# A change to a kernel

A Trainium2 kernel in raw Bass. Each change is traced through the code before it is run; then its result is given, and at the end why.

## The inputs

From the reference program:

~~~python
D_MODEL = 1024
BATCH = 1
SEQ = 256
DEPTH = 2
HEAD_DIM = 64
ROT_DIM = HEAD_DIM // 4
ROPE_THETA = 500000.0
NORM_EPS = 1e-6
Q_BLOCK = 128
D_FF = 2816
NEG_INF = -1e30
A_GROUPS = 4
A_CHUNK = 128
A_WIDTH = A_GROUPS * HEAD_DIM
B_HEADS = 12
B_KV_HEADS = 3
B_WIDTH = B_HEADS * HEAD_DIM
B_KV_WIDTH = B_KV_HEADS * HEAD_DIM
CMP_LEN = 32
CMP_STRIDE = 16
CMP_HIDDEN = 256
SLC_BLOCK = 64
SLC_TOPN = 8
WINDOW = 512
N_BRANCH = 3
FORCE_SCORE = 1e4
C_HEADS = 8
C_WIDTH = C_HEADS * HEAD_DIM
IDX_HEADS = 4
IDX_DIM = 32
IDX_ROT = IDX_DIM // 4
DSA_TOPK = 256
D_HEADS = 8
D_WIDTH = D_HEADS * HEAD_DIM
MOBA_BLOCK = 256
MOBA_TOPK = 3
EVEN_SPLITS = (2 * A_WIDTH, B_WIDTH) + (B_KV_WIDTH,) * 6 + (B_HEADS * N_BRANCH,)
ODD_SPLITS = (C_WIDTH, HEAD_DIM, HEAD_DIM, IDX_HEADS * IDX_DIM, IDX_DIM, IDX_HEADS, D_WIDTH, D_WIDTH, D_WIDTH)
EVEN_IN = sum(EVEN_SPLITS)
ODD_IN = sum(ODD_SPLITS)
MIX_OUT = A_WIDTH + B_WIDTH
N_EVEN = (DEPTH + 1) // 2
N_ODD = DEPTH // 2
RWKV_HEADS = 8
def setup_inputs(seed=0):
    out = dict(first_inputs(seed))
    for name, value in second_inputs(seed + 1).items():
        if name != "x":
            out[name + "_2"] = value
    return out
def setup_inputs(seed=0):
    import zlib
    import numpy as np
    out = dict(_drawn_inputs(seed))
    spreads = {}
    factors = {'rwkv_ln_g_2': 4.416,
     'rwkv_ln_b_2': 2.934,
     'vres_b_2': 81.53,
     'mla_q_norm_g_2': 8.0,
     'mla_kv_norm_g_2': 5.687,
     'mla_qk_norm_q_2': 8.0,
     'mla_qk_norm_k_2': 8.0,
     'gdn_norm_g_2': 3.225,
     'vres_mu_2': 8.0,
     'vres_down_2': 4.417,
     'vres_up_2': 4.374,
     'ple_norm_g_2': 2.668}
    for name, (base, spread) in spreads.items():
        noise = np.random.default_rng([zlib.crc32(name.encode()), seed]).standard_normal(out[name].shape)
        drawn = base * np.exp(spread * noise) if base else spread * noise
        out[name] = jnp.asarray(drawn.astype(out[name].dtype))
    for name, factor in factors.items():
        out[name] = (out[name] * factor).astype(out[name].dtype)
    return out
~~~

## The kernel

This version passes the check below. Parts that the changes do not touch are left out, as marked.

~~~python
from collections import namedtuple
from contextlib import ExitStack
import numpy as np
import concourse.bass as bass
from concourse import mybir
F32 = mybir.dt.float32
BF16 = mybir.dt.bfloat16
I32 = mybir.dt.int32
U32 = mybir.dt.uint32
ALU = mybir.AluOpType
ACT = mybir.ActivationFunctionType
AX = mybir.AxisListType.X
P = 128
S = 256
# ... lines 15 to 19 left out
GROUP = 256
# ... lines 21 to 138 left out
NE, QUAD, BLOCK, ROUNDS, GROUPS = 8, 4, 32, 3, 14
# ... lines 140 to 153 left out
    for at, (group, kind, i) in enumerate(mixture_units()):
# ... lines 155 to 217 left out
        self.before = None
# ... lines 219 to 233 left out
        self.arena = sb("arena", self.arena_size)
        self.even_weights = self.arena[:, self.arena_size - EVEN_WEIGHTS:self.arena_size]
        self.psum = self.ctx.enter_context(nc.psum_tensor("psum", [P, 8, BANK], F32))
# ... lines 237 to 242 left out
        self.ident = self.const("ident")
# ... lines 244 to 272 left out
        self.prog = prog
# ... lines 274 to 284 left out
    def semaphore(self, name):
        s = self.ctx.enter_context(self.prog.nc.semaphore(f"{name}_{self.number}"))
        self.sems.append(s)
        return s
# ... lines 289 to 292 left out
        self.prog.before = self
# ... lines 294 to 302 left out
    def __init__(self, prog, at=0):
        self.prog, self.at = prog, at
    def take(self, *shape, align=1):
        n = int(np.prod(shape))
        assert self.at + n <= self.prog.arena_size, ("arena", self.at, n, self.prog.arena_size)
        v = self.prog.arena[:, self.at:self.at + n]
        self.at += n
        if len(shape) == 1:
            return v
        names = "abcd"[:len(shape)]
        kw = {names[i]: shape[i] for i in range(len(shape) - 1)}
        return v.rearrange(f"p ({' '.join(names)}) -> p {' '.join(names)}", **kw)
# ... lines 315 to 318 left out
        self.prog, self.pieces = prog, pieces
# ... lines 320 to 336 left out
def chunk_weights(prog, flat, widths, places, kt=KT):
# ... lines 338 to 356 left out
def transposes(prog, sources, dst, width=P, gains=None):
# ... lines 358 to 390 left out
    def __init__(self, prog, ph, xn, gain, scaled=True, rows=None, rstd=None):
        self.prog, self.xn, self.gain, self.scaled = prog, xn, gain, scaled
        self.rows, self.rstd = (prog.x, prog.rstd) if rows is None else (rows, rstd)
        self.piece_scaled, self.turned = ph.semaphore("piece_scaled"), ph.semaphore("turned")
        self.turned_by = [ph.semaphore("xT_by_scalar"), ph.semaphore("xT_by_vector")]
    def on_tensor(self, pe):
        prog = self.prog
# ... lines 398 to 411 left out
        prog = self.prog
# ... lines 413 to 426 left out
        prog = self.prog
# ... lines 428 to 434 left out
    def __init__(self, prog, ph, junk, order=None):
        self.prog, self.junk = prog, junk
# ... lines 437 to 440 left out
        prog = self.prog
# ... lines 442 to 451 left out
        prog = self.prog
# ... lines 453 to 459 left out
        self.prog, self.junk, self.order, self.gain, self.rows = prog, junk, order, gain, rows
# ... lines 461 to 464 left out
        prog = self.prog
# ... lines 466 to 485 left out
        prog = self.prog
# ... lines 487 to 501 left out
        last = pe.transpose(prog.psum[:, bank, k * P:(k + 1) * P], prog.x[:, b, n * BANK + k * P:n * BANK + (k + 1) * P], prog.ident)
# ... lines 503 to 508 left out
    def __init__(self, prog, ph, junk, gain, banks, norm=True):
        self.prog, self.junk, self.gain, self.banks, self.norm = prog, junk, gain, banks, norm
        self.added, self.squared = ph.semaphore("added"), ph.semaphore("squared")
        self.turned, self.copied = ph.semaphore("first_rows_turned"), ph.semaphore("first_rows_copied")
# ... lines 513 to 516 left out
        prog = self.prog
# ... lines 518 to 528 left out
class Entry:
    def __init__(self, prog, ph, junk, gain, banks, blocks=LAST_ROWS, norm=True):
        self.prog, self.junk, self.gain, self.banks, self.blocks, self.norm = prog, junk, gain, banks, blocks, norm
        self.turned, self.copied = ph.semaphore("rows_turned"), ph.semaphore("rows_copied")
# ... lines 533 to 540 left out
    def on_vector(self, dve):
        for i, ((b, n), bank) in enumerate(zip(self.blocks, self.banks)):
            dve.wait_ge(self.turned, i + 1)
            to, of = self.prog.xT[:, 4 * n:4 * n + 4, b * P:(b + 1) * P], self.prog.psum[:, bank, :].rearrange("p (k t) -> p k t", k=4)
            if self.gain is None:
                dve.tensor_copy(to, of).then_inc(self.copied, 1)
            else:
                dve.tensor_tensor(to, of, spread(self.gain[:, 4 * n:4 * n + 4].unsqueeze(2), 4, P), ALU.mult).then_inc(self.copied, 1)
# ... lines 549 to 556 left out
        prog = self.prog
# ... lines 558 to 575 left out
def feed_forward(prog, weights, gain, factor=1.0, after=(), side=None, loads=None, meanwhile=None, fresh=False, exit_gain=None, then="rows", last_norm=None):
    total, psum, ring = FF_PAIRS, prog.psum, prog.ring
    mem = Arena(prog)
# ... lines 579 to 583 left out
    hT = mem.take(total, 8, P)
    temps_at = mem.at
    u2, v, first_gate, gate1, p1 = (mem.take(GROUP) for _ in range(5))
    up, silu = mem.take(2, GROUP), mem.take(2, GROUP)
    p1_wide, u2_wide, v_wide = (Arena(prog, temps_at + i * BANK).take(BANK) for i in range(3))
    for part in (side, meanwhile):
# ... lines 590 to 613 left out
    with prog.phase() as ph:
        made, turned, acc_made, pair_used = (ph.semaphore(n) for n in ("made", "hidden_turned", "acc_made", "pair_used"))
# ... lines 616 to 624 left out
        for part in (side, meanwhile):
# ... lines 626 to 651 left out
        def _(pe):
# ... lines 653 to 686 left out
            def turn(c):
                pe.wait_ge(posted, posted_at(c, "hidden0"))
                if c:
                    pe.wait_ge(copied, c)
                for t in range(2):
                    for i in range(2):
                        last = pe.transpose(psum[:, TURN_BANK, (2 * t + i) * P:(2 * t + i + 1) * P], up[:, i, t * P:(t + 1) * P],
                                            prog.ident)
                last.then_inc(turned, 1)
# ... lines 696 to 713 left out
            prog.wait_load(pe, "ident")
# ... lines 715 to 742 left out
        def _(act):
            def copy_turned(c):
                act.wait_ge(turned, c + 1)
                act.activation(hT[:, c, 0:4, :].rearrange("p j t -> p (j t)"), psum[:, TURN_BANK, :], ACT.Copy).then_inc(copied, 1)
# ... lines 747 to 751 left out
            for c in range(total):
                act.wait_ge(made, made_at(c, "P1"))
                act.activation(p1, psum[:, UP_BANK["P1"], 0:GROUP], ACT.Copy).then_inc(p1_copied, 1)
                if c:
                    copy_turned(c - 1)
                    act.wait_ge(made, made_at(c, "P2"))
                    act.activation(silu[:, 0, :], psum[:, UP_BANK["P2"], 0:GROUP], ACT.Silu, scale=prog.rstd[:, 0:1]).then_inc(silu_ready, 1)
                else:
                    act.wait_ge(first_posted, 1)
                    act.wait_ge(entry.ready, 1)
                    act.activation(silu[:, 0, :], first_gate, ACT.Silu, scale=prog.rstd[:, 0:1]).then_inc(silu_ready, 1)
                act.wait_ge(posted, posted_at(c, "gate1"))
                act.activation(silu[:, 1, :], gate1, ACT.Silu, scale=prog.rstd[:, 1:2]).then_inc(silu_ready, 1)
# ... lines 765 to 772 left out
            act.activation(p1_wide, psum[:, DOWN_BANK["P1"], :], ACT.Copy).then_inc(p1_copied, 1)
# ... lines 774 to 779 left out
        def _(dve):
# ... lines 781 to 854 left out
            def finish(c):
# ... lines 856 to 858 left out
                dve.scalar_tensor_tensor(up[:, 1, :], up[:, 1, :], prog.rstd[:, 1:2], silu[:, 1, :], ALU.mult, ALU.mult).then_inc(posted, 1)
# ... lines 860 to 862 left out
                dve.scalar_tensor_tensor(up[:, 0, :], up[:, 0, :], prog.rstd[:, 0:1], silu[:, 0, :], ALU.mult, ALU.mult).then_inc(posted, 1)
# ... lines 864 to 935 left out
        turned, bank_full = ph.semaphore("turned"), ph.semaphore("bank_full")
# ... lines 937 to 987 left out
def attention(prog, groups, mem):
# ... lines 989 to 993 left out
    psum = prog.psum
# ... lines 995 to 1000 left out
    with prog.phase() as ph:
        scores, shifted, least_ready, probs, turned, product, taken, inverse, added = (
            ph.semaphore(n) for n in ("scores", "shifted", "least_ready", "probs", "turned", "product", "taken", "inverse",
                                      "added"))
# ... lines 1005 to 1009 left out
        def _(pe):
# ... lines 1011 to 1027 left out
            def turn(i, g):
                pe.wait_ge(probs, i + 1)
                t = t_of(i, g)
                for x in range(2):
                    if i:
                        pe.wait_ge(turned_copied[x], i)
                    for j in range(g.half):
                        for c in range(g.blocks):
                            at = (j * g.blocks + c) * P
                            last = pe.transpose(psum[0:g.keys, 4 + x, at:at + P],
                                                t[:, x * g.half + j, c * P:c * P + g.keys], prog.ident)
                    last.then_inc(turned, 1)
# ... lines 1040 to 1060 left out
        def _(dve):
# ... lines 1062 to 1076 left out
            def back(i, g):
# ... lines 1078 to 1087 left out
                for branch, (out, add) in enumerate(g.outs):
                    by = g.by_branch(inv)[:, :, branch, :]
                    dve.tensor_tensor(product_of(i, g, tmp[i % 2], branch) if add else out,
                                      product_of(i, g, psum[:, 6 + i % 2, :], branch),
                                      spread(by.unsqueeze(3), *by.shape[1:], HD), ALU.mult).then_inc(taken, 1)
# ... lines 1093 to 1111 left out
        def _(act):
            def copies(i, g):
                for x in range(1 if g.count == 8 else 2):
# ... lines 1115 to 1118 left out
                    act.activation(pT_sb[i % 2][0:g.keys, x, 0:n], psum[0:g.keys, 4 + x, 0:n], ACT.Copy).then_inc(turned_copied[x], 1)
# ... lines 1120 to 1141 left out
def causal_groups(prog, heads, mask, out):
    groups = []
# ... lines 1144 to 1154 left out
        self.prog = prog
        n1, n2 = prog.const_at["freq"][1], prog.const_at["freq2"][1]
        self.n1, self.n = n1, n1 + n2
        prog.cos = prog.rope[:, 0:TB * self.n].rearrange("p (b f) -> p b f", b=TB)
        prog.sin = prog.rope[:, TB * self.n:2 * TB * self.n].rearrange("p (b f) -> p b f", b=TB)
# ... lines 1160 to 1165 left out
        prog, pos, angle, turns, r, wrapped, n, n1 = self.prog, self.pos, self.angle, self.turns, self.r, self.wrapped, self.n, self.n1
# ... lines 1167 to 1221 left out
def even_mixer(prog, w_in, w_out, w_next, exit_gain):
# ... lines 1223 to 1227 left out
    mem = Arena(prog)
# ... lines 1229 to 1238 left out
    sums, hidden = mem.take(S), mem.take(2, P)
# ... lines 1240 to 1249 left out
    psum = prog.psum
# ... lines 1251 to 1253 left out
    with prog.phase() as ph:
        bank_full, z_scalar, z_vector = ph.semaphore("bank_full"), ph.semaphore("z_by_scalar"), ph.semaphore("z_by_vector")
        doubled, unturned, rotated = ph.semaphore("doubled"), ph.semaphore("plain_copied"), ph.semaphore("rotated")
        turned = ph.semaphore("tiles_turned")
# ... lines 1258 to 1278 left out
        def _(pe):
# ... lines 1280 to 1296 left out
            def turn(bank, sources):
                for i, source in enumerate(sources):
                    for b in range(TB):
                        last = pe.transpose(psum[:, bank, i * S + b * P:i * S + (b + 1) * P], source(b), prog.ident)
                last.then_inc(turned, 1)
            def turn_sums():
                pe.wait_ge(sums_copied, 1)
                for t in range(2):
                    last = pe.transpose(psum[:, 5, t * P:(t + 1) * P], sums[:, t * P:(t + 1) * P], prog.ident)
# ... lines 1306 to 1313 left out
            for f in range(3):
                turn(4 + f, (tile(2 * f), tile(2 * f + 1)))
# ... lines 1316 to 1327 left out
            for t in range(2):
                last = pe.matmul(psum[:, 4, 0:NG * NC], w2k[:, t, :], hidden[:, t, 0:NG * NC], start=(t == 0), stop=(t == 1))
            last.then_inc(made, 1)
            for g in range(NG):
                for t in range(2):
                    last = pe.matmul(psum[0:NC, 5, g * HD:(g + 1) * HD], hidden[:, t, HD + g * NC:HD + (g + 1) * NC],
# ... lines 1334 to 1344 left out
            for i in range(2):
                pe.wait_ge(copied, i + 1)
                turn(4 + i, [lambda b, t=t: rot[:, b, 3 * i * HD + t * HD:3 * i * HD + t * HD + P] for t in range(2)])
            for i, p in enumerate((5, 0)):
                pe.wait_ge(gated_out, 4 * (i + 1))
                turn(6 + i, (lambda b: raw_pair(b, p), lambda b: rot_pair(b, p)))
# ... lines 1351 to 1354 left out
            for p in range(1, 5):
                f = 6 + p
                pe.wait_ge(turned_by[f % 2], (f - 4) // 2 + 1)
                turn(4 + (p - 1), (lambda b: raw_pair(b, p), lambda b: rot_pair(b, p)))
# ... lines 1359 to 1367 left out
        def _(act):
            def fill(f):
                act.wait_ge(turned, f + 1)
                act.activation(fill_to(f), psum[:, fill_bank(f), :], ACT.Copy, scale=-SCORE_SCALE if f >= 5 else 1.0)\
# ... lines 1372 to 1375 left out
            act.activation(z[:, 0, 0:512].rearrange("p (x n) -> p x n", x=2)[:, :, 0:192],
                           proj(0, 0)[:, 0:384].rearrange("p (x n) -> p x n", x=2), ACT.Copy, scale=prog.rstd[:, 0:1])
            act.activation(z[:, 0, Q5:Q5 + P], proj(0, 0)[:, 384:512], ACT.Copy, scale=prog.rstd[:, 0:1]).then_inc(z_scalar, 1)
# ... lines 1379 to 1390 left out
            act.activation(z[:, 0, KPOS:KPOS + 512], proj(2, 0), ACT.Copy, scale=prog.rstd[:, 0:1]).then_inc(z_scalar, 1)
# ... lines 1392 to 1394 left out
            act.activation(sums, psum[:, 4, 0:S], ACT.Copy).then_inc(sums_copied, 1)
            act.wait_ge(bank_full, 7)
            act.activation(z[:, 0, KPOS + 512:KPOS + 1024], proj(3, 0), ACT.Copy, scale=prog.rstd[:, 0:1]).then_inc(z_scalar, 1)
            act.wait_ge(sums_turned, 1)
            act.activation(hidden.rearrange("p t n -> p (t n)"), psum[:, 5, 0:S], ACT.Gelu_apprx_tanh).then_inc(hid, 1)
# ... lines 1400 to 1402 left out
            act.activation(z[:, 0, VS:VS + 420], proj(4, 0), ACT.Copy, scale=prog.rstd[:, 0:1]).then_inc(z_scalar, 1)
            act.activation(prog.warm, prog.ident[:, 0:1], ACT.Sigmoid)
# ... lines 1405 to 1511 left out
    groups = []
    head_out = lambda b, first, n: o[:, b, 256:256 + NH * HD].rearrange("p (x h d) -> p x h d", x=2, d=HD)[:, :, first:first + n, :]
    gate_of = lambda b: gates[:, b, :].rearrange("p (x h n) -> p x n h", x=2, n=3)
    for b in range(TB):
# ... lines 1516 to 1525 left out
        for p in (0, 3):
            groups.append(Group([[compressed(x, p + j) for j in range(3)] for x in range(2)], [(head_out(b, p, 3), False)],
                                hide=prog.const("cmp_hide")[:, b * NC:(b + 1) * NC], gate=gate_of(b)[:, :, 0:1, p:p + 3]))
        for p in (0, 2, 4):
            for branches in ((0, 1),) if b == 0 else ((0,), (1,)):
                groups.append(Group([[plain(i, x, p + j) for i in branches for j in range(2)] for x in range(2)],
                                    [(head_out(b, p, 2), True) for i in branches], mask=causal_mask(prog, b),
                                    gate=gate_of(b)[:, :, 1 + branches[0]:2 + branches[-1], p:p + 2]))
    attention(prog, groups, Arena(prog, mem.at))
    mem = Arena(prog)
    add_projection(prog, w_out, o, mem.take(KT, S), mem.take(2, BANK), exit_gain)
def odd_mixer(prog, w_in, w_out, w_next, exit_gain):
    NH, NI, ID, TOP = 8, 4, 32, 64
    QI, KI, WI, KC, VC, QD, KD, QC, VD = (0, 128, 160, 164, 228, 292, 804, 1316, 1828)
    mem = Arena(prog)
# ... lines 1541 to 1555 left out
    psum = prog.psum
    starts = np.cumsum([0] + ODD_CHUNKS).tolist()
    proj = lambda c, tb: psum[:, (2 * c + tb) % 4, 0:ODD_CHUNKS[c]]
    with prog.phase() as ph:
        bank_full, z_ready, z_vector = ph.semaphore("bank_full"), ph.semaphore("z_by_scalar"), ph.semaphore("z_by_vector")
        rotated, doubled, turned = ph.semaphore("rotated"), ph.semaphore("doubled"), ph.semaphore("tiles_turned")
# ... lines 1562 to 1577 left out
        def _(pe):
# ... lines 1579 to 1593 left out
            def turn(bank, sources):
                for i, source in enumerate(sources):
                    for b in range(TB):
                        last = pe.transpose(psum[:, bank, i * S + b * P:i * S + (b + 1) * P], source(b), prog.ident)
                last.then_inc(turned, 1)
# ... lines 1599 to 1603 left out
            turn(4, (lambda b: z[:, b, QI:QI + P], lambda b: ki4[:, b].rearrange("p h d -> p (h d)")))
            turn(5, (lambda b: kc2[:, b].rearrange("p x d -> p (x d)"),))
# ... lines 1606 to 1619 left out
            for i, at in enumerate((QD, KD, QC)):
                pe.wait_ge(rotated, 4 + i)
                for j in range(2):
# ... lines 1623 to 1625 left out
                    turn(4 + (f - 2) % 4, [lambda b, p=p: z[:, b, at + p * P:at + (p + 1) * P] for p in (2 * j, 2 * j + 1)])
# ... lines 1627 to 1638 left out
        def _(act):
            def fill(f):
                act.wait_ge(turned, f + 1)
                act.activation(fill_to(f), psum[:, fill_bank(f), :], ACT.Copy, scale=-SCORE_SCALE if f in QUERIES else 1.0)\
                   .then_inc(turned_by[0], 1)
            def empty(c, tb):
                act.wait_ge(bank_full, 2 * c + tb + 1)
                act.activation(z[:, tb, starts[c]:starts[c + 1]], proj(c, tb), ACT.Copy, scale=prog.rstd[:, tb:tb + 1]).then_inc(z_ready, 1)
# ... lines 1647 to 1727 left out
    groups = causal_groups(prog, moba, lambda b: causal_mask(prog, b), out(512)) + \
        causal_groups(prog, dsa, lambda b: hide_all[:, b, 0:(b + 1) * P], out(0))
    attention(prog, groups, Arena(prog, mem.at))
    mem = Arena(prog)
# ... lines 1732 to 1742 left out
def chains(prog, layer, kept, o, merge_weights):
    r, g, psum = kept.r, kept.g, prog.psum
# ... lines 1745 to 1747 left out
    hide, ident, ident32 = (prog.const(n).bitcast(BF16) for n in ("hide_halves", "ident_halves", "ident32_halves"))
# ... lines 1749 to 1757 left out
    part, half, quarter = ([in_16(x_t[:, at:at + 4]), prog.arena[:, to * BANK:(to + 1) * BANK].rearrange("p (j t) -> p j t", j=16)]
                           for at, to in ((24, 4), (28, 3), (16, 1)))
# ... lines 1760 to 1794 left out
    with prog.phase() as ph:
# ... lines 1796 to 1799 left out
        expanded, turned, turned_copied, part_ready, first_32, second_32, first_64, second_64 = (ph.semaphore(n) for n in (
            "expanded", "turned", "turned_copied", "part_ready", "first_32", "second_32", "first_64", "second_64"))
# ... lines 1802 to 1804 left out
        joined_32, first_64_copied, joined_64 = (
            [ph.semaphore(f"{n}_by_{by}") for by in ("scalar", "vector")]
# ... lines 1807 to 1819 left out
        def _(pe):
# ... lines 1821 to 1833 left out
            def decays(k):
                if k >= 2:
                    pe.wait_ge(gamma_done, 4 * (k - 1))
                pe.matmul(psum[:, 4 + k % 2, :], hide, spread(ident.unsqueeze(1), 4, P), start=True, stop=False, skip_group_check=True)
# ... lines 1838 to 1886 left out
            def turn(q):
                pe.wait_ge(expanded, q + 1)
                if q < 4:
                    pe.wait_ge(g_masked, 24)
                elif q >= 6:
                    pe.wait_ge(squashed, 9 - q)
                for j in range(4):
                    last = pe.transpose(psum[:, row_bank[q // 4][q % 4], j * P:(j + 1) * P], x_t[:, 4 * q + j, :], prog.ident)
                last.then_inc(turned, 1)
            def first_to_32(c):
# ... lines 1897 to 1899 left out
                pe.matmul(out, ident, spread(ident32.unsqueeze(1), 16, 32), start=True, stop=False, skip_group_check=True)
                for j in range(16):
                    for rows in rows_64:
                        last = pe.matmul(out[rows, j * 32:(j + 1) * 32], x[rows, 16 * c + j, rows], part[c][rows, j, :], start=False,
# ... lines 1904 to 1923 left out
            def second_to_64(c):
                pe.wait_ge(joined_32[1], 4 * c + 4)
                for by in range(2):
                    pe.wait_ge(first_64_copied[by], c + 1)
# ... lines 1928 to 2062 left out
            for q in range(4):
                repeat_row(next(again), 1)
                turn(q)
# ... lines 2066 to 2080 left out
            turn(4)
            turn(5)
            second_to_128(0, 0)
            turn(6)
            second_to_128(0, 1)
            turn(7)
# ... lines 2087 to 2125 left out
        def _(act):
# ... lines 2127 to 2134 left out
            def copy_turned(q):
                act.wait_ge(turned, q + 1)
                act.activation(x[:, 4 * q:4 * q + 4, :], by_head(psum[:, row_bank[q // 4][q % 4], :]), ACT.Copy).then_inc(turned_copied, 1)
            def join_32(c):
                act.wait_ge(second_32, 2 * c + 2)
                for i, rows in enumerate(rows_32):
                    if i >= 2:
                        act.wait_ge(joined_32[1], 4 * c + i - 1)
                    act.activation(x[rows, mats(c), 32 * i:32 * i + 16], by_16(psum[rows, row_bank[c][1], :])[:, :, 0:16], ACT.Copy)\
                       .then_inc(joined_32[0], 1)
            def copy_first_64(c):
                act.wait_ge(first_64, 2 * c + 1)
                act.activation(half[c][32:64], by_16(psum[32:64, row_bank[c][0], :]), ACT.Copy).then_inc(first_64_copied[0], 1)
            def join_64(c):
                act.wait_ge(second_64, 3 * c + 1)
                act.activation(x_t[0:32, mats(c), 32:64], by_16(psum[0:32, row_bank[c][1], :]), ACT.Copy).then_inc(joined_64[0], 1)
            def copy_first_128(c, e):
# ... lines 2152 to 2154 left out
                act.activation(whole[HD:P, 2 * e:2 * e + 2], psum[HD:P, row_bank[c][2 * e], :].rearrange("p (f n) -> p f n", f=2), ACT.Copy).then_inc(first_128_copied, 1)
            def take_r(name, dst, src):
                act.wait_ge(r_made, R_MADE[name])
                act.activation(dst, src, ACT.Copy).then_inc(r_copied, 1)
# ... lines 2159 to 2169 left out
            for q in range(4):
                copy_turned(q)
# ... lines 2172 to 2177 left out
            copy_turned(4)
            copy_turned(5)
            copy_turned(6)
            copy_turned(7)
# ... lines 2182 to 2185 left out
            act.activation(g_y[:, 0, :], psum[:, 6, :], ACT.Copy).then_inc(g_y_copied, 1)
# ... lines 2187 to 2198 left out
        def _(pool):
# ... lines 2200 to 2211 left out
            def blocks_beside(c):
                for rows in rows_32:
                    block_rows(part[c], slice(0, 8), r_scores[:, c, :, 0, 1, :], rows, "level4").then_inc(part_ready, 1)
                    block_rows(part[c], slice(8, 16), g_scores[:, c, :, 1, :], rows, "level4").then_inc(part_ready, 1)
# ... lines 2216 to 2363 left out
class BranchMemory:
    def __init__(self, prog, layer):
        mem = Arena(prog)
# ... lines 2367 to 2375 left out
        mem.at = self.free_at + 16 * P
# ... lines 2377 to 2432 left out
        for dst, name in ((self.a_log, "gdn_a_log_2"), (self.dt, "gdn_dt_bias_2"), (self.g.gain, "gdn_norm_g_2"),
                          (self.gain_q, "mla_qk_norm_q_2"), (self.gain_k, "mla_qk_norm_k_2")):
            prog.load_row(dst, f"{name}{layer}", group=f"branch_rows{layer}")
    def load_rows(self, prog, layer, mem):
        self.rows = mem.take(2 * BANK)
        prog.load_row(self.rows[:, 0:BANK], f"rwkv_ln_g_2{layer}", group=f"rwkv_ln{layer}")
        prog.load_row(self.rows[:, BANK:2 * BANK], f"rwkv_ln_b_2{layer}", group=f"rwkv_ln{layer}")
PICKS = tuple(range(9, 15))
LAST_NORM_AT = 22016
def prepare(prog, layer, feat, tok, gain, kept, v_first, normed=None):
    NOPE, PE_W, QK = 64, 32, 96
    psum, ident, cols = prog.psum, prog.ident, prog.col
# ... lines 2445 to 2467 left out
    with prog.phase() as ph:
# ... lines 2469 to 2504 left out
        def _(pe):
# ... lines 2506 to 2534 left out
            def turn(bank, src):
                for i in range(PAIRS):
                    last = pe.transpose(psum[:, bank, i * P:(i + 1) * P], src(i), ident)
                last.then_inc(blocks_turned, 1)
# ... lines 2539 to 2602 left out
            for i in range(3):
                for b in range(TB):
                    last = pe.transpose(psum[:, 4 + i // 2, i % 2 * S + b * P:i % 2 * S + (b + 1) * P],
                                        z[:, b, i * P:(i + 1) * P], ident)
# ... lines 2607 to 2621 left out
            for b in range(TB):
                turn(4 + b, lambda i: v[:, i, b * P:(b + 1) * P])
# ... lines 2624 to 2635 left out
            turn(4, lambda i: r.bk[:, 0, i, 0:P])
            features(14, 6, 2)
            pe.wait_ge(q_taken, 2)
            turn(6, lambda i: r.bk[:, 1, i, 0:P])
# ... lines 2640 to 2659 left out
            for b in range(TB):
                turn(4 + b, lambda i: conv[:, 8 + i, b * P:(b + 1) * P])
            turn(6, lambda i: g.qk[:, i, 0, 1, :])
            def turn_heads(n, bank):
                src = q_mla if n < 4 else k_mla
                for j in range(4):
                    last = pe.transpose(psum[0:QK, bank, j * P:(j + 1) * P], src[:, j % 2, 2 * (n % 4) + j // 2, :], ident)
# ... lines 2667 to 2685 left out
        def _(act):
            def copy(o, i, scale=1.0):
                return act.activation(o, i, ACT.Copy, scale=scale)
# ... lines 2689 to 2701 left out
            def copy_turned(bank, dst, n):
                act.wait_ge(blocks_turned, n)
                copy(dst, psum[:, bank, :]).then_inc(turned_copied, 1)
# ... lines 2705 to 2712 left out
            if normed is not None:
                for b in range(TB):
                    act.activation(prog.x[:, b, :], normed[:, b, :], ACT.Copy, scale=prog.two_rstds[:, b:b + 1]).then_inc(rows_normed, 1)
# ... lines 2716 to 2784 left out
            for b in range(TB):
                copy_turned(4 + b, kept.r_tok[:, 0, b, :], TURNED["v"] + b + 1)
# ... lines 2787 to 2798 left out
            copy_turned(4, kept.r_tok[:, 1, 0, :], TURNED["b"] + 1)
# ... lines 2800 to 2807 left out
            copy_turned(6, kept.r_tok[:, 2, 0, :], TURNED["k"] + 1)
# ... lines 2809 to 2820 left out
            for b in range(TB):
                copy_turned(4 + b, kept.g_tok[:, 1, b, :], TURNED["gv"] + b + 1)
# ... lines 2823 to 3014 left out
        self.prog, self.at = prog, 0
    def take(self, *shape):
        n = int(np.prod(shape))
        assert self.at + n <= RING, ("ring", self.at, n)
        v = self.prog.ring[:, self.at:self.at + n]
        self.at += n
        if len(shape) == 1:
            return v
        names = "abcd"[:len(shape)]
        kw = {names[i]: shape[i] for i in range(len(shape) - 1)}
        return v.rearrange(f"p ({' '.join(names)}) -> p {' '.join(names)}", **kw)
# ... lines 3026 to 3037 left out
def join_branches(prog, layer, kept, o, weights, small_loads, next_pieces, exit_gain=None):
    r, g, psum, ident = kept.r, kept.g, prog.psum, prog.ident
# ... lines 3040 to 3069 left out
    with prog.phase() as ph:
        scores, shifted, least_ready, probs, turned, product, inverse, taken = (ph.semaphore(n) for n in (
            "scores", "shifted", "least_ready", "probs", "probs_turned", "product", "inverse", "taken"))
# ... lines 3073 to 3100 left out
        def _(pe):
# ... lines 3102 to 3111 left out
            def turn(i):
                pe.wait_ge(probs, i + 1)
                b, at, n = attended[i]
                for x in range(2):
                    if i:
                        pe.wait_ge(turned_copied[x], i)
                    for j in range(n):
                        for c in range(b + 1):
                            to = (j * (b + 1) + c) * P
                            last = pe.transpose(psum[:, 2 + x, to:to + P], probs_of(i)[:, x * n + j, c * P:(c + 1) * P], ident)
                    last.then_inc(turned, 1)
# ... lines 3123 to 3146 left out
            def turn_branch(n):
# ... lines 3148 to 3159 left out
                for half in range(2):
                    for i in range(2):
                        for b in range(TB):
                            c = x * BANK + (2 * half + i) * P
                            last = pe.transpose(psum[:, o_bank(n) + half, i * S + b * P:i * S + (b + 1) * P], o[:, b, c:c + P], ident)
                    last.then_inc(o_turned, 1)
            def branch(n):
# ... lines 3167 to 3173 left out
                if b == 0:
                    weights.wait(pe, 9 + x)
                    for by in range(2):
                        pe.wait_ge(oT_copied[by], turned_order.index(x) + 1)
# ... lines 3178 to 3181 left out
            def turn_merged(j):
# ... lines 3183 to 3188 left out
                for half in range(2):
                    for i in range(2):
                        for b in range(TB):
                            c = (2 * half + i) * P
                            last = pe.transpose(psum[:, 6 + half, i * S + b * P:i * S + (b + 1) * P],
                                                gates[number[j, 0, b]][:, c:c + P], ident)
# ... lines 3195 to 3214 left out
            turn(0)
# ... lines 3216 to 3218 left out
            turn(1)
# ... lines 3220 to 3222 left out
            turn(2)
# ... lines 3224 to 3241 left out
        def _(act):
# ... lines 3243 to 3253 left out
            def copy_turned(i):
                act.wait_ge(turned, 2 * i + 1)
                if i >= 2:
                    act.wait_ge(product, i - 1)
                act.activation(pT_sb[:, i % 2, 0:BANK], psum[:, 2, :], ACT.Copy).then_inc(turned_copied[0], 1)
            def copy_branch(n):
                act.wait_ge(o_turned, 2 * n + 1)
                act.activation(oT[:, n, 0:2, :].rearrange("p i t -> p (i t)"), psum[:, o_bank(n), :], ACT.Copy).then_inc(oT_copied[0], 1)
            def copy_merged(j):
                act.wait_ge(merged_turned, 2 * j + 1)
                act.activation(mT[:, 4 * j:4 * j + 2, :].rearrange("p i t -> p (i t)"), psum[:, 6, :], ACT.Copy)\
# ... lines 3265 to 3268 left out
            copy_turned(0)
# ... lines 3270 to 3273 left out
            copy_turned(1)
            exponentials(2)
            squash(2)
            copy_turned(2)
# ... lines 3278 to 3303 left out
        def _(dve):
# ... lines 3305 to 3314 left out
            def copy_turned(i):
                dve.wait_ge(turned, 2 * i + 2)
                if i >= 2:
                    dve.wait_ge(product, i - 1)
                dve.tensor_copy(pT_sb[:, i % 2, BANK:2 * BANK], psum[:, 3, :]).then_inc(turned_copied[1], 1)
# ... lines 3320 to 3353 left out
            copy_turned(0)
# ... lines 3355 to 3365 left out
            copy_turned(1)
            front(2)
            back(1)
            copy_turned(2)
# ... lines 3370 to 3401 left out
class Mixture:
    def __init__(self, prog, stream, gain, side):
        self.prog, self.stream, self.gain, self.side = prog, stream, gain, side
        self.mem = Arena(prog)
# ... lines 3406 to 3421 left out
    def run(self):
        prog, stream, gain, side, mem, router, slot = (
            self.prog, self.stream, self.gain, self.side, self.mem, self.router, self.slot)
        psum = prog.psum
        units = mixture_units()
        groups = NE // QUAD * GROUPS
        loads = [len(range(s, len(units), UNIT_SLOTS)) for s in range(UNIT_SLOTS)]
        W = QUAD * BLOCK * ROUNDS
        xn = mem.take(TB, D)
        side.place(mem)
        top, top_i, top_f = mem.take(TB, 8), mem.take(TB, 8).bitcast(U32), mem.take(TB, 8)
        logits, w, picked, share = mem.take(TB, NE), mem.take(TB, NE), mem.take(TB, NE), mem.take(TB, 2)
        taken, absent, place, counts = mem.take(TB, NE), mem.take(TB, NE), mem.take(TB, NE), mem.take(NE)
        most, more = mem.take(1), mem.take(2)
# ... lines 3436 to 3448 stand in the diff
             down_ready, down_taken, scattered, rows_added, place_moved) = (ph.semaphore(n) for n in (
# ... lines 3450 to 3457 stand in the diff
            USED, TILES, DOWNS = 9 * groups, ROUNDS * groups, 2 * ROUNDS * groups
            def wait_released(eng, k, i):
                u = units[i]
                if u.kind == "up" and u.i == KT - 1:
                    eng.wait_ge(tile_ready, k * TILES + ROUNDS * (u.group + 1))
                elif u.kind == "down" and u.i % 2:
                    eng.wait_ge(down_ready, k * DOWNS + 2 * ROUNDS * u.group + ROUNDS * (u.i // 2 + 1))
# ... lines 3465 to 3486 left out
            def _(pe):
# ... lines 3488 to 3490 left out
                def gather(k, q):
                    for i in range(KT):
# ... lines 3493 to 3496 left out
                        for b in range(TB):
                            last = pe.matmul(psum[:, i, 0:W], xn[:, b, i * P:(i + 1) * P], pick[:, b, q, :], start=(b == 0), stop=(b == TB - 1))
                        last.then_inc(gathered, 1)
                def up(k, i):
# ... lines 3501 to 3503 left out
                    if u.group % GROUPS == 0:
                        pe.wait_ge(xg_by[u.i % 2], k * KT + u.group // GROUPS * 4 + u.i // 2 + 1)
                    for r in range(ROUNDS):
                        if u.i == 0 and u.group:
                            pe.wait_ge(hidden_ready, k * TILES + ROUNDS * (u.group - 1) + r + 1)
                        for j in range(QUAD):
                            last = pe.matmul(psum[part(j), r, :], xg[:, u.i, u.group // GROUPS, r * P + BLOCK * j:r * P + BLOCK * (j + 1)],
                                             m[:, j, :], start=(u.i == 0), stop=(u.i == KT - 1))
                        if u.i == KT - 1:
# ... lines 3513 to 3534 stand in the diff
                            pe.wait_ge(rows_added, k * 8 + 4)
                    for r in range(ROUNDS):
# ... lines 3537 to 3543 stand in the diff
                    if not c:
                        last.then_inc(unit_used, 1)
                def turn_weights(k):
                    pe.wait_ge(weighted, k + 1)
                    pe.wait_ge(down_taken, k * DOWNS + 2 * ROUNDS)
                    for n in range(12):
                        q, r, b = n // 6, n // 2 % 3, n % 2
                        last = pe.transpose(psum[:, 3 + n // 4, n % 4 * P:(n % 4 + 1) * P], pick_w[:, b, q, r * P:(r + 1) * P], prog.ident)
                        if n % 4 == 3:
                            last.then_inc(weights_turned, 1)
                def scatter(q, b, n, bank):
                    for r in range(ROUNDS):
                        last = pe.matmul(psum[:, bank, :], turned_w[:, 6 * q + 2 * r + b, :], acc[:, r, n * BANK:(n + 1) * BANK],
                                         start=(r == 0), stop=(r == ROUNDS - 1))
# ... lines 3558 to 3577 left out
                with pe.Fori(0, n_passes) as k:
                    pe.wait_ge(pass_open, k + 1)
                    pe.wait_ge(picks_ready, k + 1)
                    pe.wait_ge(rows_scaled, TB)
                    gather(k, 0)
                    gather(k, 1)
                    pe.wait_ge(xg_by[0], k * KT + 6)
# ... lines 3585 to 3600 stand in the diff
                        up(k, i)
                    for n in range(2):
                        pe.wait_ge(down_taken, k * DOWNS + 2 * ROUNDS * (groups - 1) + ROUNDS * (n + 1))
                        for b in range(TB):
                            scatter(1, b, n, (0, 1, 2, 4)[2 * n + b])
                for i in range(AHEAD):
# ... lines 3607 to 3615 stand in the diff
                    act.activation(xn[:, b, :], prog.x[:, b, :], ACT.Copy, scale=prog.rstd[:, b:b + 1]).then_inc(rows_scaled, 1)
                side.on_scalar(act, 0, 4)
                act.wait_ge(done, SHARES)
                act.activation(share[:, :, 0], share[:, :, 1], ACT.Sigmoid, scale=-1.0).then_inc(shared, 1)
                act.wait_ge(shared, 1)
                act.activation(share[:, :, 1], share[:, :, 1], ACT.Sigmoid).then_inc(shared, 1)
                side.on_scalar(act, 1, 4)
                side.root(act)
                with act.Fori(0, passes(act)) as k:
                    for q in range(2):
                        for i in range(0, KT, 2):
# ... lines 3627 to 3634 stand in the diff
                                act.activation(turned_w[:, 4 * i:4 * i + 4, :].rearrange("p n t -> p (n t)"), psum[:, 3 + i, :], ACT.Copy)\
                                   .then_inc(weights_copied, 1)
# ... lines 3637 to 3643 stand in the diff
            @ph.block.vector
            def _(dve):
                iota = prog.const("iota")
                within = spread(iota[:, 0:CAP].rearrange("p (r t) -> p r t", r=ROUNDS).unsqueeze(2), ROUNDS, QUAD, BLOCK)
                def make_picks():
                    for q in range(2):
                        for b in range(TB):
                            last = dve.tensor_tensor(by_slot(pick[:, b, q, :]), within, of_expert(place, b, q), ALU.is_equal)
                    last.then_inc(picks_ready, 1)
                def weigh_picks():
                    for q in range(2):
                        for b in range(TB):
                            last = dve.tensor_tensor(by_slot(pick_w[:, b, q, :]), by_slot(pick[:, b, q, :]), of_expert(w, b, q), ALU.mult)
                    last.then_inc(weighted, 1)
# ... lines 3658 to 3666 stand in the diff
                            dve.wait_ge(down_ready, k * DOWNS + 2 * ROUNDS * g + ROUNDS * n + r + 1)
                            at = acc[:, r, n * BANK:(n + 1) * BANK]
                            if g % GROUPS:
                                last = dve.tensor_tensor(at, at, psum[:, down_bank(n, r), :], ALU.add)
                            else:
                                last = dve.tensor_copy(at, psum[:, down_bank(n, r), :])
                            last.then_inc(down_taken, 1)
# ... lines 3674 to 3716 left out
                do(dve.tensor_tensor(w, w, picked, ALU.add))
                side.mean_on_vector(dve)
                side.invert_on_vector(dve)
                with dve.Fori(0, passes(dve)) as k:
                    for q in range(2):
                        for i in range(1, KT, 2):
# ... lines 3723 to 3746 stand in the diff
                    dve.tensor_copy(counts[:, 0:1], most).then_inc(pass_open, 1)
class Embedding:
    def __init__(self, prog, layer):
        self.prog, self.layer, self.loaded = prog, layer, False
    def load_first(self, queue, mem):
        prog, layer = self.prog, self.layer
# ... lines 3753 to 3776 left out
    def on_scalar(self, act, b, bank):
        act.wait_ge(self.made, b + 1)
        for n in range(2):
            act.activation(self.e[:, b, n * BANK:(n + 1) * BANK], self.prog.psum[:, bank + n, :], ACT.Copy).then_inc(self.taken, 1)
# ... lines 3781 to 3795 left out
    def half_on_scalar(self, act, i, bank):
        at = self.e[:, i // 2, i % 2 * BANK:(i % 2 + 1) * BANK]
        act.wait_ge(self.made, i + 1)
        act.activation(at, self.prog.psum[:, bank, :], ACT.Copy).then_inc(self.taken, 1)
# ... lines 3800 to 3822 left out
    def add(self, weights, gates, junk, last, entered=False):
        prog, e = self.prog, self.e
# ... lines 3825 to 3878 left out
def build(nc, inp, tables, out):
    prog = Program(nc, inp, tables)
    with prog.ctx:
        at, n = prog.const_at["ident"]
        assert at == 0
        prog.load("ident", prog.consts[:, 0:n], inp["consts"][:, 0:n], nc.sync)
# ... lines 3885 to 3888 left out
        prog.queue = nc.sync
# ... lines 3890 to 3894 left out
        prog.out = out.rearrange("p (b d) -> p b d", b=TB)
        prog.stored = prog.ctx.enter_context(nc.semaphore("stored"))
# ... lines 3897 to 3949 left out
~~~

## The check

Each version is built for the chip and then run in the instruction-level simulator with its race detector on. The run must end, and the outputs must be finite and agree with the reference within bounds. A version can fail by a data race, a semaphore race, a deadlock, NaN or inf, wrong values, a read of memory that it has not written, or a refusal by the build. The simulator fills memory that was never written with NaN and refuses most reads of bytes that still belong to an earlier tile.

## Change 1, to the kernel above

~~~diff
--- before.py
+++ after.py
@@ -3436,13 +3436,15 @@
         table_f, table = mem.take(MAX_PASSES + 1), mem.take(MAX_PASSES + 1).bitcast(I32)
         pick, pick_w, turned_w = mem.take(TB, 2, W), mem.take(TB, 2, W), mem.take(12, P)
         xg, acc = mem.take(KT, 2, W), mem.take(ROUNDS, D)
-        hidden, silu, hT = mem.take(ROUNDS, S), mem.take(ROUNDS, S), mem.take(2, W)
+        hidden, silu, hT = mem.take(ROUNDS, S), mem.take(ROUNDS, S), mem.take(ROUNDS, 2, P)
         numbers = prog.const("iota")[:, 0:NE]
         by_slot = lambda v: v.rearrange("p (r j t) -> p r j t", r=ROUNDS, j=QUAD)
         of_expert = lambda v, b, q: spread(v[:, b, QUAD * q:QUAD * (q + 1)].unsqueeze(1).unsqueeze(3), ROUNDS, QUAD, BLOCK)
         by_expert = lambda v: v.rearrange("p (j n) -> p j n", j=QUAD)
         part = lambda j: slice(BLOCK * j, BLOCK * (j + 1))
         down_bank = lambda n, r: ((3, 4, 5), (6, 7, 3))[n][r]
+        in_halves = lambda v: v.rearrange("p r (c t) -> p (r c) t", c=2)
+        hidden_T = lambda n: in_halves(silu).rearrange("p (r c) t -> p r c t", c=2) if n == groups - 1 else hT
         with prog.phase() as ph:
             made, shared, done, ranked = (ph.semaphore(n) for n in ("made", "shared", "done", "ranked"))
             (pass_open, picks_ready, gathered, weighted, weights_turned, weights_copied, unit_used, tile_ready, silu_ready, hidden_ready,
@@ -3450,8 +3452,7 @@
                  "pass_open", "picks_ready", "gathered", "weighted", "weights_turned", "weights_copied", "unit_used", "tile_ready",
                  "silu_ready", "hidden_ready", "down_ready", "down_taken", "scattered", "rows_added", "place_moved"))
             xg_by = [ph.semaphore("xg_by_scalar"), ph.semaphore("xg_by_vector")]
-            turned = [ph.semaphore("first_half_turned"), ph.semaphore("second_half_turned")]
-            hT_by = [ph.semaphore("hT_by_scalar"), ph.semaphore("hT_by_vector")]
+            hidden_turned = ph.semaphore("hidden_turned")
             entry = Entry(prog, ph, xn[:, 0].rearrange("p (i n) -> p i n", i=2), gain, (6, 7))
             rows_scaled = ph.semaphore("rows_scaled")
             side.begin(ph)
@@ -3513,22 +3514,15 @@
                             last.then_inc(tile_ready, 1)
                     if u.i < KT - 1:
                         last.then_inc(unit_used, 1)
-                def turn(k, n):
-                    pe.wait_ge(hidden_ready, k * TILES + ROUNDS * (n + 1))
-                    if n:
-                        pe.wait_ge(down_taken, k * DOWNS + 2 * ROUNDS * n)
-                    for c in range(2):
-                        for r in range(ROUNDS):
-                            last = pe.transpose(psum[:, 6 + c, r * P:(r + 1) * P], hidden[:, r, c * P:(c + 1) * P], prog.ident)
-                        last.then_inc(turned[c], 1)
                 def down(k, i):
                     u = units[i]
                     n, c = u.i // 2, u.i % 2
                     wait_unit(k, i)
                     m = by_expert(slot(i))
                     if u.i == 0:
-                        for by in range(2):
-                            pe.wait_ge(hT_by[by], k * groups + u.group + 1)
+                        pe.wait_ge(hidden_turned, k * groups + u.group + 1)
+                        if u.group:
+                            pe.wait_ge(down_taken, k * DOWNS + 2 * ROUNDS * u.group)
                         if u.group == 1:
                             pe.wait_ge(weights_copied, k * 3 + 3)
                         if u.group == GROUPS:
@@ -3537,7 +3531,7 @@
                         if u.i == 2 and r == 2:
                             pe.wait_ge(down_taken, k * DOWNS + 2 * ROUNDS * u.group + 1)
                         for j in range(QUAD):
-                            last = pe.matmul(psum[part(j), down_bank(n, r), :], hT[:, c, r * P + BLOCK * j:r * P + BLOCK * (j + 1)], m[:, j, :],
+                            last = pe.matmul(psum[part(j), down_bank(n, r), :], hidden_T(u.group)[:, r, c, part(j)], m[:, j, :],
                                              start=(c == 0), stop=(c == 1))
                         if c:
                             last.then_inc(down_ready, 1)
@@ -3585,16 +3579,12 @@
                     pe.wait_ge(xg_by[1], k * KT + 5)
                     for i, u in enumerate(units):
                         if u.kind == "down":
-                            if u.group == groups - 1 and u.i == 0:
-                                turn(k, u.group)
                             down(k, i)
                             continue
-                        if u.i == 2 and u.group:
-                            turn(k, u.group - 1)
                         if u.i == 4 and u.group == 2:
                             turn_weights(k)
                         if u.i == 4 and u.group == GROUPS + 1:
-                            pe.wait_ge(hT_by[0], k * groups + GROUPS + 1)
+                            pe.wait_ge(down_taken, k * DOWNS + 2 * ROUNDS * GROUPS)
                             for b in range(TB):
                                 for n in range(2):
                                     scatter(0, b, n, 3 + 2 * b + n)
@@ -3607,9 +3597,6 @@
                     pe.wait_ge(prog.unit_loaded[i], n_passes * (16 * loads[i]) + 16)
             @ph.block.scalar
             def _(act):
-                def copy_turned(k, n):
-                    act.wait_ge(turned[0], k * groups + n + 1)
-                    act.activation(hT[:, 0, :], psum[:, 6, 0:W], ACT.Copy).then_inc(hT_by[0], 1)
                 entry.on_scalar(act)
                 act.wait_ge(entry.ready, 1)
                 for b in range(TB):
@@ -3627,8 +3614,6 @@
                             act.wait_ge(gathered, k * (2 * KT) + q * KT + i + 1)
                             act.activation(xg[:, i, q, :], psum[:, i, 0:W], ACT.Copy, scale=gain[:, i:i + 1]).then_inc(xg_by[0], 1)
                     for n in range(groups):
-                        if n:
-                            copy_turned(k, n - 1)
                         if n == 2:
                             for i in range(3):
                                 act.wait_ge(weights_turned, k * 3 + i + 1)
@@ -3637,7 +3622,6 @@
                         for r in range(ROUNDS):
                             act.wait_ge(tile_ready, k * TILES + ROUNDS * n + r + 1)
                             act.activation(silu[:, r, :], psum[:, r, 0:S], ACT.Silu).then_inc(silu_ready, 1)
-                    copy_turned(k, groups - 1)
             @ph.block.gpsimd
             def _(pool):
                 side.scale_on_pool(pool)
@@ -3658,9 +3642,13 @@
                 def product(k, n, r):
                     dve.wait_ge(silu_ready, k * TILES + ROUNDS * n + r + 1)
                     dve.tensor_tensor(hidden[:, r, :], silu[:, r, :], psum[:, r, S:2 * S], ALU.mult).then_inc(hidden_ready, 1)
-                def copy_turned(k, n):
-                    dve.wait_ge(turned[1], k * groups + n + 1)
-                    dve.tensor_copy(hT[:, 1, :], psum[:, 7, 0:W]).then_inc(hT_by[1], 1)
+                def turn_hidden(k, n):
+                    dve.wait_ge(hidden_ready, k * TILES + ROUNDS * (n + 1))
+                    to, of = hidden_T(n).rearrange("p r c t -> p (r c) t"), in_halves(hidden)
+                    for j in range(QUAD):
+                        for m in range(QUAD):
+                            last = dve.transpose(to[part(m), :, part(j)], of[part(j), :, part(m)])
+                    last.then_inc(hidden_turned, 1)
                 def take_down(k, g):
                     for n in range(2):
                         for r in range(ROUNDS):
@@ -3723,24 +3711,27 @@
                             dve.wait_ge(gathered, k * (2 * KT) + q * KT + i + 1)
                             dve.tensor_scalar(xg[:, i, q, :], psum[:, i, 0:W], gain[:, i:i + 1], None, ALU.mult).then_inc(xg_by[1], 1)
                     for n in range(groups):
-                        if n:
-                            copy_turned(k, n - 1)
                         if n == 3:
                             dve.wait_ge(weights_turned, k * 3 + 3)
                             dve.tensor_scalar(place, place, float(-CAP), None, ALU.add).then_inc(place_moved, 1)
                         if n == GROUPS + 1:
                             for i in range(4):
                                 add_rows(k, i, i // 2, i % 2, 3 + i)
+                        if n:
+                            dve.wait_ge(hidden_turned, k * groups + n)
                         for r in range(ROUNDS):
                             product(k, n, r)
                         if n == 0:
                             weigh_picks()
+                        if n == groups - 1:
+                            turn_hidden(k, n)
                         if n:
                             take_down(k, n - 1)
+                        if n < groups - 1:
+                            turn_hidden(k, n)
                         if n == 4:
                             dve.wait_ge(place_moved, k + 1)
                             make_picks()
-                    copy_turned(k, groups - 1)
                     take_down(k, groups - 1)
                     for i in range(4):
                         add_rows(k, 4 + i, i % 2, i // 2, (0, 1, 2, 4)[i])
~~~

### Trace

1. Hunks in order.
- Allocation: `hT` goes from `(2, W)` to `(ROUNDS, 2, P)`; lambdas `in_halves` and `hidden_T` are added, the latter giving `silu` for `n == groups - 1` and `hT` otherwise.
- Semaphores: `turned[2]` and `hT_by[2]` go; `hidden_turned` comes.
- Tensor engine: `turn` (PE transposes into banks 6 and 7) goes; `down` waits on `hidden_turned` and `down_taken`; the stationary operand becomes `hidden_T(u.group)[:, r, c, part(j)]`; the two `turn` calls go; the scatter wait moves from `hT_by[0]` to `down_taken`.
- Scalar engine: `copy_turned` and its two call sites go.
- Vector engine: `copy_turned` becomes `turn_hidden` (16 DVE transposes); a wait on `hidden_turned` precedes the products; the last group turns before `take_down`, the others after it.

2. Shapes. W = 4*32*3 = 384, so the old `hT` took 768 elements and the new one takes 3*2*128 = 768. `silu` is 3*256 = 768. No space changes. `in_halves` merges r (step 256) with c (step 128, count 2) into one dim of 6 with step 128, which is a regular stride. `groups` = 8//4*14 = 28 is defined before the lambda.

3. Is the transposition the right one? `of[part(j), :, part(m)]` is 32 partitions by six blocks of 32; `to[part(m), :, part(j)]` has the same shape. The Trainium skill's vector engine page says that the DVE transposes 32x32 blocks independently, SBUF to SBUF. Block (r, c) of slots 32j.. and features 32m.. therefore lands on partitions 32m.., columns 32j... Over j, m in 0..3 every partition and column of `to` is written. `down` reads `[:, r, c, part(j)]`: K = 128 features of half c, M = 32 slots of expert j. The old operand `hT[:, c, r * P + BLOCK * j:...]` held the same values. No unwritten byte is read.

4. Is the transpose legal? Both operands lie in SBUF, there is one input, and both partition starts are multiples of 32. Input and output quadrants differ when j != m; that page treats a change of start quadrant only as a reason to hold an instruction, and its hang needs two SBUF inputs. It lists no 4-byte ban and says nothing of the 3-D pattern. Six whole blocks of 32 unit-step elements satisfy the stated multiple of 32, so nothing found points to a refusal, although the builder's own check is not visible.

5. Read after write on `hidden`. `product` ends `.then_inc(hidden_ready, 1)`, three per group. `turn_hidden` waits for `k * TILES + ROUNDS * (n + 1)`: 3 at n=0, 45 at n=14, 84 at n=27, with TILES = 84 per pass. This is an explicit wait on the same engine, so the skill's warning about stale same-engine reads is met.

6. Write after read on `hidden`. Product n must follow the transposes of n-1: `dve.wait_ge(hidden_turned, k * groups + n)`. At n=1 it needs 1, at 14 it needs 14, at 27 it needs 27, and one increment is made per group by the last of 16 transposes on a strict FIFO. At n=0 of the next pass there is no such wait. The preceding `take_down(k, 27)` waits for `down_ready`, which the PE raises only after its wait for `hidden_turned` 28, so the order holds across the back edge.

7. Can `turn_hidden` overwrite `hT` while `down` reads it? For n from 1 to 26 the call follows `take_down(k, n - 1)`, whose final wait is `down_ready` at k*168 + 6(n-1) + 6. The sixth increment comes from the last matmul of the group (n=1, c=1, r=2), and PE matmuls complete in order. At n=0 of a later pass, `take_down` of group 26 in the earlier pass has closed it.

8. The last group turns before `take_down(26)`, while `down(26)` may still be reading `hT`. Its target is `silu`, so that clash does not exist. The vector engine's own reads of `silu` are over by the `hidden_ready` wait at 84. The Scalar engine wrote it for group 27 before the products read it. Its next write is group 0 of the next pass, after `tile_ready` raised by PE matmuls that stand after `down(27)` in the PE's order. The reads end before that write.

9. Removed waits. `turn` carried `hidden_ready` and `down_taken`.
- `down` now has `down_taken` at `k * DOWNS + 2 * ROUNDS * u.group` when the group is nonzero: 6 for group 1, 162 for group 27. Banks 3 to 7 are thus emptied before being rewritten, and `acc` additions keep their order.
- `hidden_turned` implies `hidden_ready`, hence that banks 0 to 2 were read before the end-of-pass scatter into 0, 1, 2, 4.
- For group 0, banks 3 to 7 last held gather q=1. The scalar copies of banks 4 and 6 precede its silu; the vector copies of 3, 5 and 7 precede the products. `hidden_turned` 1 follows both, so no bank conflict arises.

10. The scatter at `u.i == 4 and u.group == GROUPS + 1` writes banks 3 to 6 and reads `acc` of groups 0 to 13. The old route passed through `turn(14)`, which waited for `down_taken` 84. The new line waits for k*168 + 84 directly: all six takes of groups 0..13. Banks 6 and 7 no longer hold turned data, so no scalar copy is owed. `down(14)` remains behind `pe.wait_ge(rows_added, k * 8 + 4)`.

11. Deadlock, early trips. DVE n=0: products, `weigh_picks`, `turn_hidden(0)` gives 1. n=1: wait 1 is met; products 1 need up(1); then `take_down(0)` needs `down(0)`, whose wait of 1 is met. The unit order is left out, but bank 3's existing wait (`u.i == 2 and r == 2`) already depended on `take_down` after the next group's products, and that dependency is unchanged. `turn_hidden(1)` gives 2. `turn_weights` needs `down_taken` 6, already given; the scalar engine copies it at n=2; `down(1)` then proceeds.

12. Deadlock, middle and end. At n=14, `take_down(13)` gives 84 and `turn_hidden(14)` gives 15. The PE scatters at up(15, 4), needing 84; DVE n=15 adds the rows; `down(14)` then has 15, 84 and `rows_added` 4. At n=27: wait 27, products, turn to 28, `take_down(26)` gives 162; `down(27)` needs 28 and 162; the final `take_down` follows. No cycle appears.

13. Remaining checks. `copy_turned` on the scalar engine held no wait that its silu needs: rewriting `silu` for group n waits for `tile_ready`, which follows the PE's `hidden_ready` wait for group n-1. `hidden_turned` has one incrementing engine and monotone targets, so no wait can be met by another increment.

14. Weighing. No ordered pair lost its edge, and data placement agrees with the operand. The riskiest new access is the write of the last group into `silu`, closed by the `hidden_ready` wait before it and by the PE's order of `down(27)` before the next pass's `tile_ready`. What stays uncertain is the builder's view of a 3-D DVE transpose and the unseen unit list. The forecast is a pass.

Verdict before the run: it passes the check (chance of passing: 83 in 100).

### Result

The version passed the check. It also gave the right result on a Trainium2 chip.

## Why change 1 passed

A near version failed with a data race:

~~~text
RaceCondition: Single-core race (core 0)
WRITE(arena) without proper synchronization with prior op READ(arena) which is DVE instruction #2138, but this WRITE is only synchronized with DVE instructions through #2133.
Prior Instruction I-22661 : DVE StreamTranspose wait:S[hidden_ready_19]>=R[DVE_tmp_22652] out=[dt.float32@arena_set+23789:[[27928, 32], [128, 6], [1, 32]]] in=[dt.float32@arena_set+22253:[[27928, 32], [128, 6], [1, 32]]] 
[cut]
~~~

From that version to this one:

~~~diff
--- before.py
+++ after.py
@@ -3622,6 +3622,4 @@
                         for r in range(ROUNDS):
                             act.wait_ge(tile_ready, k * TILES + ROUNDS * n + r + 1)
-                            if n == 0 and r == 0:
-                                act.wait_ge(down_taken, k * DOWNS)
                             act.activation(silu[:, r, :], psum[:, r, 0:S], ACT.Silu).then_inc(silu_ready, 1)
             @ph.block.gpsimd
@@ -3720,4 +3718,6 @@
                             for i in range(4):
                                 add_rows(k, i, i // 2, i % 2, 3 + i)
+                        if n:
+                            dve.wait_ge(hidden_turned, k * groups + n)
                         for r in range(ROUNDS):
                             product(k, n, r)
~~~

The weakest place is the rewriting of `hidden`. For groups 1 to 27, `product(k, n, r)` follows the previous group's 16 DVE transposes, which read `hidden` on the same engine. The line `dve.wait_ge(hidden_turned, k * groups + n)` keeps it right: the previous group's last transpose raises `hidden_turned`, so the wait covers all 16.

The near version lacked that line. Its message names the reader, a `StreamTranspose` waiting on `hidden_ready`. Its addresses differ by 23789 - 22253 = 1536, two buffers of 768, which fits `hidden` as input and `hT` as output. The writer is cut off; likely it is the next group's `product`, the only printed writer of `hidden` in this loop.

The gap from #2133 to #2138 fits group 0: the third product, four operations of `weigh_picks`, then the first transpose. The chain `silu_ready`, `tile_ready`, `hidden_ready` reaches the previous products (through #2133) but no transpose.

The deciding rule follows from the message, with that `product` as the writer: program order on DVE does not count as synchronization for this write after read. The Trainium skill's vector engine page measures a same-engine read-after-write hazard, not this direction. The near version on a chip: not run.

The trace in hindsight. The forecast was right. Step 6 decided it: it names the `hidden_turned` wait, recounted as 1, 14 and 27 at n = 1, 14 and 27, and covers n = 0 of a later pass through `down_ready`.

Recounted: 28 groups, `TILES` 84, `DOWNS` 168, targets 84 and 162.

Steps 11 and 12 rested on the left-out unit order, and step 4 left the builder's check open. The pass settles both for this kernel: the 3-D transpose is accepted and no deadlock occurs. The near message also prints such a transpose, with pattern `[[27928, 32], [128, 6], [1, 32]]`.

To carry over. When a transpose moves onto the engine that also refills its source buffer, check that the refill stands behind a wait or an explicit drain that covers the last transpose; a chain that reaches only the earlier writes does not cover those reads for the race detector.
